# A change to a kernel

A Trainium2 kernel in raw Bass. Each change is traced through the code before it is run; then its result is given, and at the end why.

## The inputs

From the reference program:

~~~python
D_MODEL = 1024
BATCH = 1
SEQ = 512
DEPTH = 2
CHUNK = 64
N_MIXERS = 2
RET_HEADS = 4
RET_DK = D_MODEL // RET_HEADS
RET_DV = 2 * RET_DK
RET_QK = RET_HEADS * RET_DK
RET_VW = RET_HEADS * RET_DV
ROPE_BASE = 10000.0
ATT_HEADS = 16
ATT_DH = D_MODEL // ATT_HEADS
PAST_CHUNKS = 8
BAND_PAST = PAST_CHUNKS * CHUNK
BAND = (PAST_CHUNKS + 1) * CHUNK
MAX_REL = 256
REL_TABLE = MAX_REL + CHUNK
D_FF = 4 * D_MODEL
EPS = 1e-6
DEPTH_2 = 1
HEAD_DIM = 64
A_HEADS = 4
B_HEADS = 4
C_HEADS = 8
C_KV_HEADS = 2
A_W = A_HEADS * HEAD_DIM
B_W = B_HEADS * HEAD_DIM
C_QW = C_HEADS * HEAD_DIM
C_KVW = C_KV_HEADS * HEAD_DIM
N_BRANCH = 3
IN_SIZES = (A_W, A_W, A_W, B_W, B_W, B_W, B_HEADS, C_QW, C_KVW, C_KVW, D_MODEL, D_MODEL, D_MODEL)
IN_COLS = sum(IN_SIZES)
MOBA_BLOCK = 256
MOBA_TOPK = 3
Q_BLOCK = 128
WINDOW = 128
NUM_BUCKETS = 32
MAX_DISTANCE = 4096
D_FF_2 = 2816
CONV_WIDTH = 3
NEG = -1e30
SCALE = HEAD_DIM ** -0.5
_drawn_inputs = setup_inputs
def setup_inputs(seed=0):
    out = dict(first_inputs(seed))
    for name, value in second_inputs(seed + 1).items():
        if name != "x":
            out[name + "_2"] = value
    return out
def setup_inputs(seed=0):
    import zlib
    import numpy as np
    out = dict(_drawn_inputs(seed))
    spreads = {}
    factors = {'ret_gn_g': 4.621,
     'att_rel_bias': 23.024,
     'b_f_2': 22.136,
     'sinks_2': 7.701,
     'conv_b_2': 4.025,
     'mlp_norm_g': 4.037,
     'ln1_2': 3.106,
     'ln2_2': 3.851}
    for name, (base, spread) in spreads.items():
        noise = np.random.default_rng([zlib.crc32(name.encode()), seed]).standard_normal(out[name].shape)
        drawn = base * np.exp(spread * noise) if base else spread * noise
        out[name] = __import__('jax').numpy.asarray(drawn.astype(out[name].dtype))
    for name, factor in factors.items():
        out[name] = (out[name] * factor).astype(out[name].dtype)
    return out
~~~

## The kernel

This version passes the check below. Parts that the changes do not touch are left out, as marked.

~~~python
from contextlib import ExitStack
import numpy as np
import concourse.bass as bass
from concourse import mybir
F32 = mybir.dt.float32
F32R = mybir.dt.float32r
ALU = mybir.AluOpType
ACT = mybir.ActivationFunctionType
P = 128
S = 512
D = 1024
KT = D // P
TT = S // P
# ... lines 14 to 19 left out
RH, RK, RV, CH = 4, 256, 512, 64
# ... lines 21 to 23 left out
HEAD, WINDOW = 64, 128
FF2 = 2816
PAIRS = FF2 // P
GROUPS = [6, 6, 6, 4]
SCALE = HEAD ** -0.5
# ... lines 29 to 34 left out
C_CW = C_GN + RH * RV // P
C_CB = C_CW + 3 * 2 * PAIRS
# ... lines 37 to 44 left out
N_UNITS = U_RET + U_MLP + U_ATT + U_MLP + U_HEADS + U_MERGE + U_WO + U_GLU
P_AT, P_W = [0, 128, 384, 768], [128, 256, 384, 512]
# ... lines 47 to 56 stand in the diff
    def __init__(self, b, a=0, i=None):
        self.b, self.a, self.i = b, a, i
    def __add__(self, n):
        return Lin(self.b + n, self.a, self.i)
    def __sub__(self, n):
        return self + -n
    def __mul__(self, n):
        return Lin(self.b * n, self.a * n, self.i)
    def __floordiv__(self, n):
        assert self.a % n == 0
        return Lin(self.b // n, self.a // n, self.i)
    def __mod__(self, n):
        assert self.a % n == 0
        return self.b % n
    def val(self):
        if not self.a or self.i is None:
            return self.b
        x = self.i if self.a == 1 else self.i * self.a
        return x + self.b if self.b else x
    def fold(self, m):
        return Lin(self.b % m, self.a, self.i)
    def positive(self):
        return self.b > 0 or bool(self.a)
def lin(x):
    return x if isinstance(x, Lin) else Lin(x)
def holder(sem):
    k = [0]
    def hold(eng, *waits):
        counts = [lin(count).val() for _, count in waits]
        counts = [c if isinstance(c, int) else eng.to_reg(c) for c in counts]
        if any(not isinstance(c, int) for c in counts):
            k[0] = k[0] % 16 + 1
            eng.wait_ge(sem, k[0])
        for (of, count), c in zip(waits, counts):
            assert lin(count).b > 0 or not lin(count).a
            if lin(count).positive():
                eng.wait_ge(of, c)
# ... lines 94 to 105 left out
    def step(self, pe=1, t=1):
        self.u, self.pe, self.t = self.u + 1, self.pe + pe, self.t + t
def wait(eng, sem, count):
    count = lin(count)
    assert count.b > 0 or not count.a, count.b
    if count.positive():
        eng.wait_ge(sem, count.val())
def build(nc, stream, x_t, cols, wf, f_bias, sinks, rel_pad, rel_2, c_rope, c_decay, c_sq, c_tri, c_sel,
          c_onehot, c_masked, out):
    strips = nc.dram_tensor("bias_strips", (12, P, STRIP), F32, kind="Internal").ap()
    with ExitStack() as ctx:
        def sb(name, shape, dt=F32):
            return ctx.enter_context(nc.sbuf_tensor(name, shape, dt))
        def sem(name):
            return ctx.enter_context(nc.semaphore(name))
        raw = sb("raw", [P, RING, UNIT])
        h = sb("h", [P, KT, S])
        rbc = sb("rbc", [P, S])
# ... lines 124 to 139 left out
        arena_r = sb("arena_r", [P, 29 * S], F32R)
        colv = sb("colv", [P, N_COLS])
        small = sb("small", [P, 12, 16])
        banks = [ctx.enter_context(nc.psum_tensor(f"bank{n}", [P, S], F32)) for n in range(8)]
        def f_at(tile, n=1):
            return arena[:, tile * S:(tile + n) * S]
        def r_at(tile, n=1):
            return arena_r[:, tile * S:(tile + n) * S]
        def f32(ap):
            return ap.bitcast(F32)
# ... lines 150 to 152 left out
        ms, sd, rcol = small[:, 0, 0:4], small[:, 1, 0:4], small[:, 2, 0:4]
# ... lines 154 to 182 left out
        products_done = sem("products_done")
        tile_read = sem("tile_read")
# ... lines 185 to 231 left out
        class Heads:
            def __init__(self, n):
                self.scores = sem(f"{n}_scores")
# ... lines 235 to 238 left out
                self.probs = sem(f"{n}_probs")
                self.turned = sem(f"{n}_turned")
# ... lines 241 to 246 stand in the diff
                self.bias = [sem(f"{n}_bias0"), sem(f"{n}_bias1")]
        att = Heads("att")
        hyb = Heads("hyb")
        att_v = sem("att_v")
# ... lines 251 to 256 stand in the diff
        wf_h = sem("wf_h")
        wf_l = sem("wf_l")
# ... lines 259 to 309 left out
        af = [f_at(5), f_at(6)]
        bias = [f_at(7), f_at(8)]
        vf = arena[:, 9 * S:17 * S].rearrange("p (a t d) -> p a t d", a=8, t=TT)
        of = [f_at(9 + n) for n in range(KT)]
        sq2 = [f_at(9 + n) for n in range(4)]
        acc2 = f_at(13)
        def pair_tile(pair, a=0, b=P):
            if not pair.a:
                return arena[a:b, (9 + pair.b) * S:(10 + pair.b) * S]
# ... lines 319 to 334 stand in the diff
        ol = [r_at(8 + n) for n in range(KT)]
        gf = [f_at(n) for n in range(3)]
# ... lines 337 to 339 left out
        mg_h = [r_at(16 + n) for n in range(KT)]
        mg_l = [r_at(24 + n) for n in range(5)] + [r_at(n) for n in range(3)]
# ... lines 342 to 348 left out
        def _(sp):
# ... lines 350 to 367 left out
        def _(pe):
            at = Place()
            def mm3(dst, left, right, start, stop, check=True):
                (lh, ll), (rh, rl) = left, right
                kw = {} if check else {"skip_group_check": True}
                pe.matmul(dst, lh, rh, start=start, stop=False, **kw)
                pe.matmul(dst, lh, rl, start=False, stop=False, **kw)
                return pe.matmul(dst, ll, rh, start=False, stop=stop, **kw)
# ... lines 376 to 504 left out
            def mlp(q, n, base):
# ... lines 506 to 509 left out
                with pe.Fori(0, 3) as i:
                    at.enter(i, 16, 16, 16)
                    proj(us, first=[(u_lo, Lin(base, 8, i))])
                    for _ in range(7):
                        proj(us)
                    for _ in range(8):
                        proj()
                    at.leave(3)
                proj(us, first=[(u_lo, base + 24)])
# ... lines 519 to 526 stand in the diff
                    places = [(2, 0), (4, 0), (2, 128), (3, 0)]
                for t, (b, o) in enumerate(places):
# ... lines 529 to 536 stand in the diff
                m.then_inc(sm.scores, 1)
# ... lines 538 to 546 stand in the diff
                        m = pe.transpose(banks[b][:, o + (t - j) * P:o + (t - j) * P + P],
                                         pf[par][:, src:src + P], ident[:, :])
                m.then_inc(sm.turned, 1)
            def weigh(sm, hd, values, kind):
# ... lines 551 to 567 stand in the diff
                    proj()
                if half is not None:
                    two_tiles(attended, (xl_ready, 24) if half == 0 else None)
# ... lines 571 to 602 stand in the diff
            def spread_first():
# ... lines 604 to 611 left out
            for k in range(KT):
                m = mm3(banks[2][0:4, :], (wf_hi[:, k, :], wf_lo[:, k, :]), (x_hi[:, k, :], x_lo[:, k, :]),
                        k == 0, k == KT - 1)
            m.then_inc(f_done, 1)
            wait(pe, tile_read, at.t)
            pe.wait_ge(h_normed, KT)
# ... lines 618 to 627 stand in the diff
                if s == 1:
                    pe.wait_ge(cum_row, 1)
                if s >= 1:
                    hd = s - 1
                    turn(hyb, Lin(hd), hd % 2, "causal" if hd < 8 else "window")
                if s in HYB_UNITS or s in GATE_STEPS:
                    proj()
                if s == -1:
                    pe.wait_ge(f_row_ready, 1)
                    for t in range(TT):
# ... lines 638 to 644 stand in the diff
                              start=True, stop=True).then_inc(cum_bc, 1)
# ... lines 646 to 658 stand in the diff
                    for t in range(TT):
                        m = pe.matmul(banks[5][0:4, t * P:S], flog[:, 4 * t:4 * t + 4], tri_sb[:, 0:S - t * P],
                                      start=(t == 0), stop=(t == TT - 1))
                    m.then_inc(cum_done, 1)
            wait(pe, tile_read, at.t)
# ... lines 664 to 667 left out
            def branches(c):
# ... lines 669 to 675 left out
                m.then_inc(products_done, 1)
# ... lines 677 to 691 left out
            def down(g):
                first_pair = sum(GROUPS[:g])
# ... lines 694 to 718 left out
        def _(act):
            hold = holder(xh_ready)
            at = Place()
            next_split_made = [False]
            def split(ahead=LEAD):
                if next_split_made[0]:
                    next_split_made[0] = False
                    return
                u = at.u + ahead
                if u.a == 0 and u.b >= N_UNITS:
                    return
                wait(act, raw_landed[u % RING], (u // RING + 1) * 16)
                wait(act, products_done, at.pe)
                act.activation(w_hi[:, u % RING, :], raw[:, u % RING, :], ACT.Copy).then_inc(hi_ready, 1)
# ... lines 733 to 858 left out
            def mlp_up(base):
                for j in range(KT):
                    split()
                    at.step()
                    wait(act, u_ready, lin(base) + (j + 1))
                    act.activation(uh[j], uf[j % 2], ACT.Copy).then_inc(u_hi, 1)
# ... lines 865 to 877 left out
            def exps(sm, hd, par, window=False):
                hold(act, (sm.negmax, hd + 1))
                for t in range(TT):
                    a, w = (CP_AT[t], CP_W[t]) if window else (P_AT[t], P_W[t])
                    act.activation(pf[par][:, a:a + w], pf[par][:, a:a + w], ACT.Exp, bias=nm[par][:, t:t + 1],
# ... lines 883 to 907 stand in the diff
                    split()
# ... lines 909 to 930 stand in the diff
                    at.step(1, 0)
                wait(act, products_done, at.pe)
                for t in range(TT):
# ... lines 934 to 952 stand in the diff
            act.wait_ge(gains_made, 1)
# ... lines 954 to 976 stand in the diff
                if s in HYB_UNITS or s in GATE_STEPS:
                    split()
                    at.step()
                if 0 <= s < 16:
                    if s >= 8:
                        par = s % 2
                        act.wait_ge(hyb.negmax, s + 1)
# ... lines 984 to 992 stand in the diff
                if s == 0:
# ... lines 994 to 996 left out
                    act.activation(cum_sb, banks[5][0:4, :], ACT.Copy, scale=-1.0).then_inc(cum_row, 1)
                if s >= 1:
# ... lines 999 to 1006 stand in the diff
            act.wait_ge(hyb.o, 16)
            def merged_hi(c):
                wait(act, merged, c + 1)
                act.activation(mg_h[c.b] if not c.a else arena_r[:, bass.ds((c * S + 16 * S).val(), S)],
                               mf_at(c), ACT.Copy).then_inc(xh_ready, 1)
            split()
            at.step(1, 0)
            for j in range(KT):
                act.activation(oh[j], of[j], ACT.Copy).then_inc(o_hi, 1)
            for c in range(2):
                split()
                at.step(1, 0)
                wait(act, tile_read, at.t)
# ... lines 1020 to 1046 left out
            def his(pair):
                tile = (pair - 1).fold(12)
                hold(act, (s_ready, pair + 1))
                act.activation(sh_all[:, bass.ds(tile.val(), 1), :].rearrange("p a n -> p (a n)"), sf[pair.b % 2],
                               ACT.Copy).then_inc(s_hi, 1)
            def glu_pair(pair, first=False):
                for n in range(2):
# ... lines 1054 to 1057 left out
                    act.activation(cy[2 * (pair.b % 2) + n], cz[2 * (pair.b % 2) + n][:, 2:S + 2], ACT.Identity,
                                   scale=col(k + (C_CW + 2 * 2 * PAIRS)), bias=col(k + C_CB)).then_inc(conv_0, 1)
# ... lines 1060 to 1085 left out
        def _(dve):
            hold = holder(xh_ready)
            at = Place()
            next_split_made = [False]
            def split(ahead=LEAD):
                if next_split_made[0]:
                    next_split_made[0] = False
                    return
                u = at.u + ahead
                if u.a == 0 and u.b >= N_UNITS:
                    return
                wait(dve, hi_ready, u + 1)
                s = u % RING
                dve.tensor_tensor(w_lo[:, s, :], raw[:, s, :], f32(w_hi[:, s, :]), ALU.subtract).then_inc(lo_ready, 1)
# ... lines 1100 to 1261 left out
            def mlp_up(base):
                for j in range(KT):
                    split()
                    at.step()
                    scaled(zf[j % 2]).then_inc(tile_read, 1)
                    wait(dve, tile_read, at.t)
                    dve.scalar_tensor_tensor(uf[j % 2], zf[j % 2], 0.0, zf[j % 2], ALU.max, ALU.mult)\
                        .then_inc(u_ready, 1)
                    wait(dve, u_hi, lin(base) + (j + 1))
                    dve.tensor_tensor(ul[j], uf[j % 2], f32(uh[j]), ALU.subtract).then_inc(u_lo, 1)
# ... lines 1272 to 1285 left out
            def maxima(sm, hd, par, n_bias, kind, sink=None):
                hold(dve, (sm.scores, hd + 1), *([n_bias] if n_bias is not None else []))
                window = kind == "window"
                places = [(2, 0), (2, 128), (3, 0), (3, 256)] if window else [(2, 0), (4, 0), (2, 128), (3, 0)]
                for t, (b, o) in enumerate(places):
# ... lines 1291 to 1297 left out
                    dve.tensor_tensor_reduce(pf[par][:, a:a + w], banks[b][:, o:o + w], bt, 1.0, LOWEST,
                                             ALU.add, ALU.max, mx[par][:, t:t + 1]).then_inc(sm.biased, 1)
                wait(dve, sm.biased, hd * 4 + 4)
                if sink is None:
                    dve.tensor_scalar(nm[par], mx[par], -1.0, None, ALU.mult).then_inc(sm.negmax, 1)
                else:
# ... lines 1304 to 1310 stand in the diff
                    dve.tensor_tensor(pt_l[:, a:a + w], banks[b][:, o:o + w], f32(pt_h[:, a:a + w]),
                                      ALU.subtract).then_inc(sm.turned_lo, 1)
# ... lines 1313 to 1375 stand in the diff
            last_tiles(5, C_BOTH, 1)
            rms(BOTH)
# ... lines 1378 to 1387 stand in the diff
                if kk == 1:
                    dve.wait_ge(first_spread, 1)
                if kk:
                    for j in range(3 * kk - 3, min(3 * kk, KT)):
                        dve.scalar_tensor_tensor(h[:, j, :], h[:, j, :], col(C_FIN + j), banks[3][:, :],
# ... lines 1393 to 1400 stand in the diff
            dve.tensor_scalar(nsink, sink_b, -1.0, None, ALU.mult).then_inc(sink_ready, 1)
            split()
            at.step()
            scaled(hc_f).then_inc(tile_read, 1)
# ... lines 1405 to 1411 stand in the diff
                    if 4 <= s < 8:
# ... lines 1413 to 1415 left out
                    maxima(hyb, Lin(s), s % 2, (hyb.bias[s % 2], BIAS_COUNT[s]) if BIAS_COUNT[s] else None, kind,
                           None if s < 8 else SINK_OF[s - 8])
                if s == 0:
                    dve.wait_ge(f_act, 1)
                    dve.tensor_scalar(fe, fe, 1.0, None, ALU.add).then_inc(f_step, 1)
# ... lines 1421 to 1426 left out
                if 0 <= s < 8:
                    inverse(hyb, Lin(s), s % 2)
                elif 8 <= s < 16:
                    dve.wait_ge(hyb.exp, 4 * s + 4)
                    dve.wait_ge(sink_exp, s - 7)
# ... lines 1432 to 1444 stand in the diff
                                      banks[6][:, 0:16].rearrange("p (t a) -> p t a", t=TT),
                                      fb_b.unsqueeze(1).broadcast_to([P, TT, 4]), ALU.add).then_inc(f_step, 1)
                    dve.wait_ge(f_step, 1)
                    dve.scalar_tensor_tensor(fn, fl, -1.0, fl, ALU.mult, ALU.min).then_inc(f_step, 1)
                if s == 0:
                    dve.wait_ge(f_act, 2)
                    dve.wait_ge(f_step, 4)
                    dve.tensor_tensor(flog, fl, fn, ALU.subtract).then_inc(f_step, 1)
            def merged_lo(c):
                wait(dve, xh_ready, c + (48 + 1))
                if c.a:
                    hi, lo = (arena_r[:, bass.ds((c * S + n * S).val(), S)] for n in (16, 24))
                else:
                    hi, lo = mg_h[c.b], mg_l[c.b]
                dve.tensor_tensor(lo, mf_at(c), f32(hi), ALU.subtract).then_inc(xl_ready, 1)
            def gates(c, between=None):
                for g, b in enumerate((0, 1, 5)):
                    split()
                    at.step(1, 0)
                    wait(dve, products_done, at.pe)
                    dve.tensor_tensor(gf[g], banks[b][:, :], rbc[:, :], ALU.mult).then_inc(gate_read, 1)
                    if between:
                        between(g)
            def branches(c, gate):
                split()
                at.step(1, 0)
                wait(dve, products_done, at.pe)
                wait(dve, merged, c)
                for g in range(3):
                    wait(dve, gate_sig, c * 3 + (g + 1))
                    dve.tensor_tensor(mt[g], banks[2 + g][:, :], gate[g], ALU.mult).then_inc(branch_read, 1)
                wait(dve, branch_read, c * 3 + 3)
                dve.tensor_tensor(mt[3], mt[0], mt[1], ALU.add).then_inc(merge_a, 1)
                wait(dve, merge_a, c + 1)
                dve.tensor_tensor(mf_at(c), mt[3], mt[2], ALU.add).then_inc(merged, 1)
            def o_los(g):
                for j in range(4 * g, min(4 * g + 4, KT)):
                    wait(dve, o_hi, j + 1)
                    dve.tensor_tensor(ol[j], of[j], f32(oh[j]), ALU.subtract).then_inc(o_lo, 1)
# ... lines 1484 to 1506 left out
            def taps(pair, n):
                par = pair.b % 2
# ... lines 1509 to 1514 left out
            def product(pair):
                par = pair.b % 2
# ... lines 1517 to 1567 left out
        def _(pool):
            hold = holder(xh_ready)
# ... lines 1570 to 1671 left out
def rope_tables():
    half = RK // 2
# ... lines 1674 to 1720 left out
    for hd in range(RH):
        for at in (hd * RK, hd * RK + P, D + hd * RK, D + hd * RK + P):
# ... lines 1723 to 1826 left out
~~~

## The check

Each version is built for the chip and then run in the instruction-level simulator with its race detector on. The run must end, and the outputs must be finite and agree with the reference within bounds. A version can fail by a data race, a semaphore race, a deadlock, NaN or inf, wrong values, a read of memory that it has not written, or a refusal by the build. The simulator fills memory that was never written with NaN and refuses most reads of bytes that still belong to an earlier tile. The race detector takes semaphore waits and drains, with what follows from them, as order. Queue order serves between TensorE's matmuls and transposes, except in the row-tile case below; on another engine it does not order a compute instruction's write after an earlier compute instruction's read, whatever the distance. It also counts as data races, when nothing orders them, two engines on one PSUM bank and 32-partition quadrant, reads included; two matmuls from different row tiles of one tiling mode into one bank and quadrant; and two Pool instructions in which different Q7 cores both read or both write the same 16 partitions, the cores being counted from each operand's start partition. A wait on an engine's compute instruction covers its earlier compute instructions. Most reads of SBUF or PSUM bytes last written under another tensor's name are refused, padding included.

## Change 1, to the kernel above

~~~diff
--- before.py
+++ after.py
@@ -47,10 +47,14 @@
 T_AT, T_W = [0, 512, 896, 1152], [512, 384, 256, 128]
 CP_AT, CP_W = [0, 128, 384, 640], [128, 256, 256, 256]
 CT_AT, CT_W = [0, 256, 512, 768], [256, 256, 256, 128]
-HYB_UNITS = {-1: (2, (1, 0)), 0: (3, (1, 1)), 1: (4, (0, 0)), 2: (5, (0, 1)), 3: (6, (1, 0)), 4: (7, (1, 1)),
-             5: (8, (0, 0)), 6: (9, (0, 1)), 7: (10, (1, 0)), 9: (11, (0, 0)), 11: (12, (1, 0))}
+TURNED = [(5, 0), (6, 0), (7, 0), (6, 384)]
+TURNED_WINDOW = [(5, 0), (5, 256), (6, 0), (6, 256)]
+HYB_UNITS = {-1: 0, 0: 1, 1: 0, 2: 1, 3: 0, 4: 1, 5: 0, 6: 1, 7: 0, 9: 0, 11: 0}
+QK_OF = [4, 4, 4, 4, 4, 2, 2, 2]
+QK_LO = [0, 4, 8, 12, 16, 20, 22, 24]
+QK_HI_OF = [6, 6, 6, 6, 6, 2, 2, 2]
+QK_HI = [0, 6, 12, 18, 24, 30, 32, 34]
 GATE_STEPS = {8: 0, 10: 1, 12: 2, 13: 3, 14: 4, 15: 5}
-HYB_TILES = [2, 4, 6, 8, 10, 11, 12, 13]
 SINK_OF = [j + 4 * half for j in range(4) for half in range(2)]
 BIAS_COUNT = [16, 16, 32, 32, None, None, None, None] + [48 + 16 * (n // 2) for n in range(8)]
 class Lin:
@@ -241,6 +245,7 @@
                 self.turned_hi = sem(f"{n}_turned_hi")
                 self.turned_lo = sem(f"{n}_turned_lo")
                 self.pv = sem(f"{n}_pv")
+                self.o_part = sem(f"{n}_o_part")
                 self.o = sem(f"{n}_o")
                 self.qk_hi = sem(f"{n}_qk_hi")
                 self.qk_lo = sem(f"{n}_qk_lo")
@@ -251,6 +256,7 @@
         bias_masked = sem("bias_masked")
         stage_hi = sem("stage_hi")
         stage_lo = sem("stage_lo")
+        zeroed = sem("zeroed")
         hyb_vh = sem("hyb_vh")
         hyb_vl = sem("hyb_vl")
         hc_turned = sem("hc_turned")
@@ -319,16 +325,20 @@
             return arena[a:b, bass.ds((pair * S + 9 * S).val(), S)]
         def mf_at(c):
             return mf[:, c.b, :] if not c.a else arena[:, bass.ds((c * S + 9 * S).val(), S)]
-        ah = [[r_at(2 * n + m) for m in range(2)] for n in range(2)]
-        al = [[r_at(4 + 2 * n + m) for m in range(2)] for n in range(2)]
+        q_st, kh_st, kl_st = [r_at(0), r_at(1)], [r_at(2), r_at(3)], [r_at(4), r_at(5)]
         pt_h, pt_l = arena_r[:, 8 * S:8 * S + 1280], arena_r[:, 8 * S + 1280:8 * S + 2560]
-        vs_h, vs_l = r_at(13), r_at(14)
+        vs = r_at(13, 2).rearrange("p (t n) -> p t n", t=TT)
         ao_h = [r_at(15 + n) for n in range(KT)]
-        ao_l = [r_at(23 + n) for n in range(6)] + [r_at(n) for n in range(2)]
-        hv_h = [r_at(13 + n) for n in range(4)]
-        hv_l = [r_at(17 + n) for n in range(4)]
+        ao_l = [r_at(23 + n) for n in range(6)] + [r_at(6 + n) for n in range(2)]
+        hv = [r_at(13 + 2 * n, 2).rearrange("p (a n) -> p a n", a=4) for n in range(TT)]
         hc_f = f_at(6)
-        hc_h, hc_l = r_at(21), r_at(22)
+        hc = r_at(21, 2).rearrange("p (a n) -> p a n", a=4)
+        def two_heads(ap):
+            return ap.rearrange("p (a d) -> p a d", d=HEAD)
+        def value_hi(tile):
+            return tile.rearrange("p a (h k d) -> p (a h) k d", h=2, k=2)[:, :, 0, :]
+        def value_lo(tile):
+            return tile.rearrange("p a (h k d) -> p (a h) k d", h=2, k=2)[:, :, 1, :]
         f_row = arena[0:4, 13 * S:14 * S]
         tri_sb, cum_sb, sel_sb = f_at(16), arena[0:4, 15 * S:16 * S], arena[0:4, 14 * S:15 * S]
         oh = [r_at(n) for n in range(KT)]
@@ -519,8 +529,7 @@
                 for _ in range(7):
                     proj(us)
             mlp(1, 1, 0)
-            def scores(sm, hd, q, k, half, kind):
-                lo, hi = HEAD * half, HEAD * half + HEAD
+            def scores(sm, hd, half, kind):
                 if kind == "window":
                     places = [(2, 0), (2, 128), (3, 0), (3, 256)]
                 else:
@@ -529,8 +538,10 @@
                     w = (CP_W if kind == "window" else P_W)[t]
                     k0 = (t + 1) * P - w
                     dst = banks[b][:, o:o + w]
-                    m = mm3(dst, (q[0][lo:hi, t * P:t * P + P], q[1][lo:hi, t * P:t * P + P]),
-                        (k[0][lo:hi, k0:k0 + w], k[1][lo:hi, k0:k0 + w]), True, kind != "key", False)
+                    q = q_st[half][:, t * P:t * P + P]
+                    pe.matmul(dst, q, kh_st[half][:, k0:k0 + w], start=True, stop=False, skip_group_check=True)
+                    m = pe.matmul(dst, q, kl_st[half][:, k0:k0 + w], start=False, stop=kind != "key",
+                                  skip_group_check=True)
                     if kind == "key":
                         m = pe.matmul(dst[:, w - P:w], sqr[:, 0, :], sqr[:, 2, :],
                                       start=False, stop=True, skip_group_check=True)
@@ -538,9 +549,11 @@
             def turn(sm, hd, par, kind):
                 window = kind == "window"
                 wait(pe, sm.probs, hd * 4 + 4)
-                wait(pe, sm.o, hd)
-                places = [(5, 0), (5, 256), (6, 0), (6, 256)] if window else [(5, 0), (6, 0), (7, 0), (6, 384)]
-                for j, (b, o) in enumerate(places):
+                places = TURNED_WINDOW if window else TURNED
+                for j in (0, 1, 3, 2):
+                    b, o = places[j]
+                    if b == 7:
+                        wait(pe, sm.o, hd)
                     for t in range(j, min(j + 2, TT) if window else TT):
                         k0 = 0 if not window else (t + 1) * P - CP_W[t]
                         src = (CP_AT if window else P_AT)[t] + j * P - k0
@@ -551,17 +564,20 @@
                 window = kind == "window"
                 ta, tw = (CT_AT, CT_W) if window else (T_AT, T_W)
                 wait(pe, sm.turned_lo, hd * 4 + 4)
+                wait(pe, sm.o, hd)
                 for j in range(TT):
-                    m = mm3(banks[7][:, j * P:j * P + tw[j]], values(j),
-                            (pt_h[:, ta[j]:ta[j] + tw[j]], pt_l[:, ta[j]:ta[j] + tw[j]]),
-                            j == 0, j == TT - 1, False)
+                    dst = banks[7][:, j * P:j * P + tw[j]]
+                    pe.matmul(dst, values(j), pt_h[:, ta[j]:ta[j] + tw[j]], start=j == 0, stop=False,
+                              skip_group_check=True)
+                    m = pe.matmul(dst, values(j), pt_l[:, ta[j]:ta[j] + tw[j]], start=False, stop=j == TT - 1,
+                                  skip_group_check=True)
                 m.then_inc(sm.pv, 1)
-            def staged(j):
-                return vs_h[:, j * P:j * P + P], vs_l[:, j * P:j * P + P]
+            def staged(half):
+                return lambda j: vs[:, j, half * P:half * P + P]
             def attended(k):
                 return ao_h[k], ao_l[k]
             def att_step(s, par, unit=True, late=True, early=True, half=None):
-                head_par, pair_par = par
+                head_par = par
                 if late:
                     turn(att, s - 1, head_par, "chunk")
                 if unit:
@@ -571,32 +587,32 @@
                 if late:
                     if head_par == 0:
                         wait(pe, stage_lo, (s + 1) // 2)
-                    weigh(att, s - 1, staged, "chunk")
+                    weigh(att, s - 1, staged(head_par), "chunk")
                 if early:
-                    wait(pe, att.qk_lo, s + (3 - head_par))
+                    wait(pe, att.qk_lo, s * 2 + 4)
                     wait(pe, att.biased, (s + 1) * 4)
                     if s.b == -1:
                         pe.wait_ge(masks_ready, 1)
                         pe.wait_ge(squares_landed, 16)
                         pe.wait_ge(att_v, 8)
-                    k_of = (ah[pair_par][1], al[pair_par][1])
-                    scores(att, s + 1, (ah[pair_par][0], al[pair_par][0]), k_of, head_par, "chunk")
+                        pe.wait_ge(zeroed, 2)
+                    scores(att, s + 1, head_par, "chunk")
             proj(first=[(xl_ready, 16)], hooks={7: lambda: mean_square(2)})
             proj(hooks={4: lambda: spread_rms(2)})
             for c in range(2):
                 for kk in range(4):
                     token_major(kk, banks_read=(att_v, 0) if c and kk == 0 else None)
-            att_step(Lin(-1), (0, 0), late=False)
-            att_step(Lin(0), (1, 0), late=False)
+            att_step(Lin(-1), 0, late=False)
+            att_step(Lin(0), 1, late=False)
             for j in range(4):
-                att_step(Lin(1 + j), (j % 2, (1 + j // 2) % 2))
+                att_step(Lin(1 + j), j % 2)
             with pe.Fori(0, 2) as i:
                 at.enter(i, 4, 4, 4)
                 for j in range(4):
-                    att_step(Lin(5 + j, 4, i), (j % 2, (1 + j // 2) % 2))
+                    att_step(Lin(5 + j, 4, i), j % 2)
                 at.leave(2)
             for s in range(13, 17):
-                att_step(Lin(s), ((s + 1) % 2, (s + 1) // 2 % 2), unit=False, early=s < 15, half=s - 13)
+                att_step(Lin(s), (s + 1) % 2, unit=False, early=s < 15, half=s - 13)
             for n in range(4):
                 two_tiles(lambda k: attended(4 + k), (xl_ready, 28) if n == 0 else None)
             mlp(4, 3, 32)
@@ -618,10 +634,10 @@
             for t in range(TT):
                 m = pe.transpose(banks[3][:, t * P:t * P + P], hc_f[:, t * P:t * P + P], ident[:, :])
             m.then_inc(hc_turned, 1)
-            def hyb_values(p):
+            def hyb_values(p, half):
                 if p < 4:
-                    return lambda j: (hv_h[j][:, p * P:p * P + P], hv_l[j][:, p * P:p * P + P])
-                return lambda j: (hc_h[:, j * P:j * P + P], hc_l[:, j * P:j * P + P])
+                    return lambda j: hv[j][:, p, half * P:half * P + P]
+                return lambda j: hc[:, j, half * P:half * P + P]
             for s in range(-1, 17):
                 if 4 <= s < 8:
                     pe.wait_ge(cum_bias, s - 3)
@@ -638,7 +654,7 @@
                         m = pe.transpose(banks[6][:, 4 * t:4 * t + 4], f_row[:, t * P:t * P + P], ident[0:4, 0:4])
                     m.then_inc(f_done, 1)
                 if s >= 1:
-                    weigh(hyb, Lin(hd), hyb_values(hd // 2), "causal" if hd < 8 else "window")
+                    weigh(hyb, Lin(hd), hyb_values(hd // 2, hd % 2), "causal" if hd < 8 else "window")
                 if 4 <= s + 1 < 8:
                     wait(pe, hyb.turned_lo, 4 * s)
                     pe.matmul(banks[5][:, :], sel_sb[:, (s - 3) * P:(s - 2) * P], cum_sb[:, :],
@@ -646,13 +662,12 @@
                 if s < 15:
                     hd = s + 1
                     p = hd // 2
-                    wait(pe, hyb.qk_lo, HYB_TILES[p])
+                    wait(pe, hyb.qk_lo, QK_LO[p] + QK_OF[p] * (hd % 2 + 1) // 2)
                     wait(pe, hyb.biased, 4 * hd)
                     if hd == 0:
                         pe.wait_ge(hyb_vl, 5)
-                    kp = p % 2 if p < 4 else 0
-                    scores(hyb, hd, (ah[p % 2][0], al[p % 2][0]), (ah[kp][1], al[kp][1]), hd % 2,
-                           "relative" if hd < 4 else "key" if hd < 8 else "window")
+                        pe.wait_ge(zeroed, 4)
+                    scores(hyb, hd, hd % 2, "relative" if hd < 4 else "key" if hd < 8 else "window")
                 if s == 0:
                     pe.wait_ge(f_step, 5)
                     pe.wait_ge(tri_landed, 32)
@@ -883,25 +898,32 @@
                                    accum_out=sums[par][:, t:t + 1]).then_inc(sm.exp, 1)
             def turned_his(sm, hd, window=False):
                 wait(act, sm.turned, hd + 1)
-                places = [(5, 0), (5, 256), (6, 0), (6, 256)] if window else [(5, 0), (6, 0), (7, 0), (6, 384)]
+                places = TURNED_WINDOW if window else TURNED
                 for j, (b, o) in enumerate(places):
                     a, w = (CT_AT[j], CT_W[j]) if window else (T_AT[j], T_W[j])
                     act.activation(pt_h[:, a:a + w], banks[b][:, o:o + w], ACT.Copy).then_inc(sm.turned_hi, 1)
-            def qk_hi(sm, dst):
-                wait(act, tile_read, at.t)
-                act.activation(dst, af[0], ACT.Copy).then_inc(sm.qk_hi, 1)
+            def q_hi(sm, half):
+                a = HEAD * half
+                act.activation(q_st[half][a:a + HEAD, :], af[0][a:a + HEAD, :], ACT.Copy).then_inc(sm.qk_hi, 1)
+            def k_hi(sm, half):
+                a = HEAD * half
+                for b in (HEAD - a, a):
+                    act.activation(kh_st[half][b:b + HEAD, :], af[1][a:a + HEAD, :], ACT.Copy).then_inc(sm.qk_hi, 1)
+            def o_part(sm, dst, half):
+                lo = HEAD * half
+                act.activation(dst, banks[7][HEAD - lo:2 * HEAD - lo, :], ACT.Copy).then_inc(sm.o_part, 1)
             def out_hi(pair):
                 hold(act, (att.o, pair * 2 + 2))
                 act.activation(ao_h[pair.b] if not pair.a else arena_r[:, bass.ds((pair * S + 15 * S).val(), S)],
                                pair_tile(pair), ACT.Copy).then_inc(xh_ready, 1)
-            def att_step(s, head_par, pair_par, unit_dst=None, late=True, early=True, pair=None, half=False,
-                         ended=None):
+            def att_step(s, head_par, unit=False, late=True, early=True, pair=None, half=False, ended=None,
+                         sets=True):
                 if late:
                     if head_par == 0:
                         hold(act, (att.pv, s - 1))
-                        act.activation(vs_h, pair_tile(pair), ACT.Copy).then_inc(stage_hi, 1)
+                        act.activation(value_hi(vs), two_heads(pair_tile(pair)), ACT.Copy).then_inc(stage_hi, 1)
                     turned_his(att, s - 1)
-                if unit_dst is not None:
+                if unit:
                     split()
                     at.step()
                 if half:
@@ -909,22 +931,26 @@
                     at.step(2, 2)
                 if early:
                     exps(att, s, 1 - head_par)
-                if unit_dst is not None:
-                    qk_hi(att, unit_dst)
+                if sets:
+                    if head_par:
+                        wait(act, tile_read, at.t)
+                    q_hi(att, 1 - head_par)
+                    k_hi(att, 1 - head_par)
                 if ended is not None:
                     out_hi(ended)
                 if late:
                     lo = HEAD * head_par
                     hold(act, (att.pv, s))
-                    act.activation(pair_tile(pair, lo, lo + HEAD), banks[7][lo:lo + HEAD, :], ACT.Copy).then_inc(att.o, 1)
+                    o_part(att, pair_tile(pair, lo, lo + HEAD), head_par)
             root(2)
             keep_rms(2)
-            split()
-            at.step()
-            qk_hi(att, ah[0][0])
-            split()
-            at.step()
-            qk_hi(att, ah[0][1])
+            for _ in range(2):
+                split()
+                at.step()
+            wait(act, tile_read, at.t)
+            for n in range(2):
+                q_hi(att, n)
+                k_hi(att, n)
             for c in range(2):
                 for kk in range(4):
                     split()
@@ -934,19 +960,19 @@
                     act.activation(vf[:, 4 * c:4 * c + 4, t, :],
                                    banks[4 + t][:, :].rearrange("p (a d) -> p a d", a=4), ACT.Copy,
                                    scale=rcol[:, t:t + 1]).then_inc(att_v, 1)
-            att_step(Lin(-1), 0, 0, ah[1][0], late=False, early=False)
-            att_step(Lin(0), 1, 0, ah[1][1], late=False)
+            att_step(Lin(-1), 0, True, late=False, early=False, sets=False)
+            att_step(Lin(0), 1, True, late=False)
             for j in range(4):
-                att_step(Lin(1 + j), j % 2, None, ah[(j // 2) % 2][j % 2], pair=Lin(j // 2))
+                att_step(Lin(1 + j), j % 2, True, pair=Lin(j // 2))
             with act.Fori(0, 2) as i:
                 at.enter(i, 4, 4, 4)
                 for j in range(4):
-                    att_step(Lin(5 + j, 4, i), j % 2, None, ah[(j // 2) % 2][j % 2], pair=Lin(2 + j // 2, 2, i),
+                    att_step(Lin(5 + j, 4, i), j % 2, True, pair=Lin(2 + j // 2, 2, i),
                              ended=Lin(j // 2, 2, i) if j % 2 else None)
                 at.leave(2)
             for s in range(13, 17):
-                att_step(Lin(s), (s + 1) % 2, None, late=True, early=s < 16, pair=Lin((s - 1) // 2), half=True,
-                         ended=Lin(s - 9) if s < 16 else None)
+                att_step(Lin(s), (s + 1) % 2, early=s < 16, pair=Lin((s - 1) // 2), half=True,
+                         ended=Lin(s - 9) if s < 16 else None, sets=s == 13)
             out_hi(Lin(7))
             last_tiles(4, 3, C_MLP1, 2)
             mlp(3, 32)
@@ -954,23 +980,25 @@
             last_tiles(5, BOTH, C_BOTH, 1)
             root(BOTH)
             keep_rms(BOTH)
-            split()
-            at.step()
-            qk_hi(hyb, ah[0][0])
-            split()
-            at.step()
-            qk_hi(hyb, ah[0][1])
+            for _ in range(2):
+                split()
+                at.step()
+            wait(act, tile_read, at.t)
+            for n in range(2):
+                q_hi(hyb, n)
+                k_hi(hyb, n)
             for kk in range(4):
                 split()
                 at.step(1, 0)
             wait(act, products_done, at.pe)
             for t in range(TT):
-                act.activation(hv_h[t], banks[4 + t][:, :], ACT.Copy, scale=rcol[:, t:t + 1]).then_inc(hyb_vh, 1)
+                act.activation(value_hi(hv[t]), two_heads(banks[4 + t][:, :]), ACT.Copy, scale=rcol[:, t:t + 1])\
+                    .then_inc(hyb_vh, 1)
             act.activation(wf_hi[:, :, :], wf_raw[:, :, :], ACT.Copy).then_inc(wf_h, 1)
             split()
             at.step()
             act.wait_ge(hc_turned, 1)
-            act.activation(hc_h, banks[3][:, :], ACT.Copy).then_inc(hyb_vh, 1)
+            act.activation(value_hi(hc), two_heads(banks[3][:, :]), ACT.Copy).then_inc(hyb_vh, 1)
             for s in range(-1, 17):
                 if s >= 1:
                     turned_his(hyb, Lin(s - 1), s - 1 >= 8)
@@ -984,9 +1012,12 @@
                         act.activation(es[par], nm[par], ACT.Exp, bias=sink_b[:, SINK_OF[s - 8]:SINK_OF[s - 8] + 1])\
                             .then_inc(sink_exp, 1)
                     exps(hyb, Lin(s), s % 2, s >= 8)
-                if s in HYB_UNITS:
-                    n, dst = HYB_UNITS[s]
-                    qk_hi(hyb, ah[dst[0]][dst[1]])
+                if 0 <= s < 14:
+                    if not s % 2:
+                        wait(act, tile_read, at.t if s in HYB_UNITS else at.t - 1)
+                    q_hi(hyb, s % 2)
+                    if s < 8:
+                        k_hi(hyb, s % 2)
                 if s == -1:
                     act.wait_ge(f_step, 2)
                     act.activation(fe, fn, ACT.Exp).then_inc(f_act, 1)
@@ -999,8 +1030,7 @@
                     hd = s - 1
                     lo = HEAD * (hd % 2)
                     act.wait_ge(hyb.pv, s)
-                    act.activation(of[hd // 2][lo:lo + HEAD, :], banks[7][lo:lo + HEAD, :], ACT.Copy)\
-                        .then_inc(hyb.o, 1)
+                    o_part(hyb, of[hd // 2][lo:lo + HEAD, :], hd % 2)
                 if 4 <= s + 1 < 8:
                     act.wait_ge(cum_bc, s + 1 - 3)
                     act.activation(bias[(s + 1) % 2], banks[5][:, :], ACT.Copy).then_inc(cum_bias, 1)
@@ -1304,7 +1334,7 @@
                     dve.tensor_scalar(nm[par], mx[par], -1.0, nsink[:, sink:sink + 1], ALU.mult, ALU.min)\
                         .then_inc(sm.negmax, 1)
             def turned_los(sm, hd, window=False):
-                places = [(5, 0), (5, 256), (6, 0), (6, 256)] if window else [(5, 0), (6, 0), (7, 0), (6, 384)]
+                places = TURNED_WINDOW if window else TURNED
                 for j, (b, o) in enumerate(places):
                     a, w = (CT_AT[j], CT_W[j]) if window else (T_AT[j], T_W[j])
                     wait(dve, sm.turned_hi, hd * 4 + ((2, 2, 4, 4) if window else (1, 4, 4, 4))[j])
@@ -1313,63 +1343,97 @@
             def inverse(sm, hd, par):
                 wait(dve, sm.exp, hd * 4 + 4)
                 dve.reciprocal(rinv[par], sums[par]).then_inc(sm.rinv, 1)
-            def qk_tile(sm, n, scale, dst):
-                wait(dve, sm.qk_lo, n)
+            def qk_tile(sm, n, split_before):
+                wait(dve, sm.qk_lo, split_before)
                 wait(dve, products_done, at.pe)
-                dve.scalar_tensor_tensor(af[0], banks[(at.t - 1) % 2][:, :], scale, rbc[:, :], ALU.mult, ALU.mult)\
-                    .then_inc(tile_read, 1)
-                wait(dve, sm.qk_hi, lin(n) + 1)
-                dve.tensor_tensor(dst[1], af[0], f32(dst[0]), ALU.subtract).then_inc(sm.qk_lo, 1)
+                dve.scalar_tensor_tensor(af[n], banks[(at.t - 1) % 2][:, :], (SCALE, 1.0)[n], rbc[:, :],
+                                         ALU.mult, ALU.mult).then_inc(tile_read, 1)
+            def q_lo(sm, half, hi_before):
+                a, b = HEAD * half, HEAD - HEAD * half
+                wait(dve, sm.qk_hi, hi_before + 1)
+                dve.tensor_tensor(q_st[half][b:b + HEAD, :], af[0][a:a + HEAD, :], f32(q_st[half][a:a + HEAD, :]),
+                                  ALU.subtract).then_inc(sm.qk_lo, 1)
+            def k_lo(sm, half, hi_before):
+                a = HEAD * half
+                wait(dve, sm.qk_hi, hi_before + 3)
+                dve.tensor_tensor(kl_st[half][a:a + HEAD, :], af[1][a:a + HEAD, :], f32(kh_st[half][a:a + HEAD, :]),
+                                  ALU.subtract).then_inc(sm.qk_lo, 1)
+            def zero_rows(n):
+                wait(dve, products_done, at.pe)
+                dve.memset(f32(kl_st[0])[HEAD:P, :], 0.0).then_inc(zeroed, 1)
+                dve.memset(f32(kl_st[1])[0:HEAD, :], 0.0).then_inc(zeroed, 1)
+            def o_sum(sm, dst, half):
+                lo = HEAD * half
+                dve.tensor_tensor(dst, banks[7][lo:lo + HEAD, :], dst, ALU.add).then_inc(sm.o, 1)
             def out_lo(pair):
                 wait(dve, xh_ready, pair + (24 + 1))
                 hi, lo = (ao_h[pair.b], ao_l[pair.b]) if not pair.a else (
                     arena_r[:, bass.ds((pair * S + n * S).val(), S)] for n in (15, 23))
                 dve.tensor_tensor(lo, pair_tile(pair), f32(hi), ALU.subtract).then_inc(xl_ready, 1)
-            def att_step(s, head_par, unit=None, late=True, early=True, pair=None, half=None, ended=None):
+            def att_step(s, head_par, unit=False, late=True, early=True, pair=None, half=None, ended=None,
+                         sets=True):
                 if early:
                     hd = s
                     maxima(att, hd, 1 - head_par, (bias_masked, hd + 1), "rel")
                 if late:
                     if head_par == 0:
                         wait(dve, stage_hi, (s + 1) // 2)
-                        dve.tensor_tensor(vs_l, pair_tile(pair), f32(vs_h), ALU.subtract).then_inc(stage_lo, 1)
+                        dve.tensor_tensor(value_lo(vs), two_heads(pair_tile(pair)), f32(value_hi(vs)),
+                                          ALU.subtract).then_inc(stage_lo, 1)
                     turned_los(att, s - 1)
-                if unit is not None or half is not None:
+                if unit or half is not None:
                     split()
                 if early:
                     inverse(att, s, 1 - head_par)
+                if sets and not head_par:
+                    q_lo(att, 1, s * 3 + 3)
+                    k_lo(att, 1, s * 3 + 6)
                 if half is not None:
                     at.u = at.u + 1
                     for c in range(2):
                         at.pe, at.t = at.pe + 1, at.t + 1
                         add_tile(2 * half + c)
-                if unit is not None:
+                if unit:
                     at.step()
-                    qk_tile(att, s + 3, SCALE if unit[1] == 0 else 1.0, (ah[unit[0]][unit[1]], al[unit[0]][unit[1]]))
+                    qk_tile(att, head_par, s * 2 + (4 - 2 * head_par))
+                if sets and head_par:
+                    q_lo(att, 0, s * 3 + 6)
+                    k_lo(att, 0, s * 3 + 6)
                 if ended is not None:
                     out_lo(ended)
+                if late:
+                    lo = HEAD * head_par
+                    hold(dve, (att.o_part, s))
+                    o_sum(att, pair_tile(pair, lo, lo + HEAD), head_par)
+            def first_pair(sm, n):
+                for k in range(2):
+                    split()
+                    at.step()
+                    qk_tile(sm, k, 0)
+                    if k == 0:
+                        zero_rows(n)
+                for half in range(2):
+                    q_lo(sm, half, 3 * half)
+                    k_lo(sm, half, 3 * half)
             rms(2)
             dve.wait_ge(rbc_ready, 3)
-            for n in range(2):
-                split()
-                at.step()
-                qk_tile(att, n, (SCALE, 1.0)[n], (ah[0][n], al[0][n]))
+            first_pair(att, 0)
             for _ in range(8):
                 split()
                 at.step(1, 0)
-            att_step(Lin(-1), 0, (1, 0), late=False, early=False)
-            att_step(Lin(0), 1, (1, 1), late=False)
+            att_step(Lin(-1), 0, True, late=False, early=False, sets=False)
+            att_step(Lin(0), 1, True, late=False)
             for j in range(4):
-                att_step(Lin(1 + j), j % 2, ((j // 2) % 2, j % 2), pair=Lin(j // 2))
+                att_step(Lin(1 + j), j % 2, True, pair=Lin(j // 2))
             with dve.Fori(0, 2) as i:
                 at.enter(i, 4, 4, 4)
                 for j in range(4):
-                    att_step(Lin(5 + j, 4, i), j % 2, ((j // 2) % 2, j % 2), pair=Lin(2 + j // 2, 2, i),
+                    att_step(Lin(5 + j, 4, i), j % 2, True, pair=Lin(2 + j // 2, 2, i),
                              ended=Lin(j // 2, 2, i) if j % 2 else None)
                 at.leave(2)
             for s in range(13, 17):
-                att_step(Lin(s), (s + 1) % 2, None, early=s < 16, pair=Lin((s - 1) // 2), half=s - 13,
-                         ended=Lin(s - 9) if s < 16 else None)
+                att_step(Lin(s), (s + 1) % 2, early=s < 16, pair=Lin((s - 1) // 2), half=s - 13,
+                         ended=Lin(s - 9) if s < 16 else None, sets=s == 13)
             out_lo(Lin(7))
             last_tiles(4, C_MLP1, 2)
             mlp(3, 32)
@@ -1378,10 +1442,7 @@
             dve.wait_ge(rbc_ready, BOTH + 1)
             dve.wait_ge(r_first_ready, 1)
             make_diag(r_first).then_inc(first_diag, 1)
-            for n in range(2):
-                split()
-                at.step()
-                qk_tile(hyb, n, (SCALE, 1.0)[n], (ah[0][n], al[0][n]))
+            first_pair(hyb, 1)
             for kk in range(4):
                 split()
                 at.step(1, 0)
@@ -1393,8 +1454,8 @@
                                                  ALU.mult, ALU.mult).then_inc(h_normed, 1)
             for t in range(TT):
                 wait(dve, hyb_vh, t + 1)
-                dve.scalar_tensor_tensor(hv_l[t], banks[4 + t][:, :], rcol[:, t:t + 1], f32(hv_h[t]),
-                                         ALU.mult, ALU.subtract).then_inc(hyb_vl, 1)
+                dve.scalar_tensor_tensor(value_lo(hv[t]), two_heads(banks[4 + t][:, :]), rcol[:, t:t + 1],
+                                         f32(value_hi(hv[t])), ALU.mult, ALU.subtract).then_inc(hyb_vl, 1)
             dve.wait_ge(wf_h, 1)
             dve.tensor_tensor(wf_lo[:, :, :], wf_raw[:, :, :], f32(wf_hi[:, :, :]), ALU.subtract).then_inc(wf_l, 1)
             dve.wait_ge(small_in, 48)
@@ -1405,7 +1466,8 @@
             dve.wait_ge(f_done, 1)
             dve.tensor_tensor(f_row, banks[2][0:4, :], rbc[0:4, :], ALU.mult).then_inc(f_row_ready, 1)
             dve.wait_ge(hyb_vh, 5)
-            dve.tensor_tensor(hc_l, banks[3][:, :], f32(hc_h), ALU.subtract).then_inc(hyb_vl, 1)
+            dve.tensor_tensor(value_lo(hc), two_heads(banks[3][:, :]), f32(value_hi(hc)), ALU.subtract)\
+                .then_inc(hyb_vl, 1)
             for s in range(-1, 17):
                 if 0 <= s < 16:
                     kind = "rel" if s < 4 else "key" if s < 8 else "window"
@@ -1432,13 +1494,25 @@
                     dve.tensor_tensor(sums2[s % 2], sums[s % 2], es[s % 2], ALU.add).then_inc(sink_sum, 1)
                     dve.wait_ge(sink_sum, s - 7)
                     dve.reciprocal(rinv[s % 2], sums2[s % 2]).then_inc(hyb.rinv, 1)
+                p = s // 2 + 1
+                if 0 <= s < 14 and s % 2:
+                    q_lo(hyb, 1, QK_HI[p] + QK_HI_OF[p] // 2)
+                    if p < 5:
+                        k_lo(hyb, 1, QK_HI[p] + QK_HI_OF[p] // 2)
                 if s in HYB_UNITS:
-                    n, (a, b) = HYB_UNITS[s]
                     at.step()
-                    qk_tile(hyb, n, SCALE if b == 0 else 1.0, (ah[a][b], al[a][b]))
+                    qk_tile(hyb, HYB_UNITS[s], QK_LO[(s + 3) // 2])
+                if 0 <= s < 14 and not s % 2:
+                    q_lo(hyb, 0, QK_HI[p])
+                    if p < 5:
+                        k_lo(hyb, 0, QK_HI[p])
                 if s in GATE_STEPS:
                     at.step()
                     scaled(gate_0[GATE_STEPS[s]]).then_inc(tile_read, 1)
+                if s >= 1:
+                    lo = HEAD * ((s - 1) % 2)
+                    dve.wait_ge(hyb.o_part, s)
+                    o_sum(hyb, of[(s - 1) // 2][lo:lo + HEAD, :], (s - 1) % 2)
                 if s == -1:
                     dve.wait_ge(f_done, 2)
                     dve.tensor_tensor(fl.rearrange("p (t a) -> p t a", t=TT),
~~~

### Trace

1. Hunks in order.
 - Tables: `TURNED`, `TURNED_WINDOW`, `HYB_UNITS`, `QK_LO`, `QK_HI`.
 - New semaphores `o_part` and `zeroed`.
 - Layout: `q_st`, `kh_st`, `kl_st` on r tiles 0 to 5; `vs` on 13 and 14; `hv` on 13 to 20; `hc` on 21 and 22; the last two `ao_l` tiles move to 6 and 7.
 - PE `scores`: two matmuls with K=128 into banks 2 to 4.
 - PE `turn`: order 0, 1, 3, 2, with the `sm.o` wait only before bank 7.
 - PE `weigh`: two matmuls into bank 7 after `sm.o`.
 - PE `att_step` and hybrid: new `qk_lo` counts and `zeroed` waits.
 - ACT: `q_hi`, `k_hi`, `o_part`, interleaved value copies.
 - DVE: `qk_tile` into `af[0]` and `af[1]`, `q_lo`, `k_lo`, `zero_rows`, `o_sum`.

2. Scores algebra. For half 0, `q_st[0]` rows 0:64 hold q hi and rows 64:128 hold q lo. `kh_st[0]` holds k hi in both row halves. `kl_st[0]` holds k lo in 0:64 and zeros in 64:128. The two products give qh·kh + ql·kh + qh·kl, the same three terms as `mm3`. Half 1 mirrors this, with its zeros at 0:64. The zeros are written by the memsets under the arena_r name, and PE waits `zeroed` 2, then 4 in the hybrid. This closes.

3. Values layout. `value_hi` views 4×256 as 8 groups with stride 128, taking the first 64 columns of each. `two_heads` gives 8×64 in order (t, half). `vs[:, j, half*128:+128]` is then hi then lo of that half. Bank 7 rows 0:64 carry the hi product and rows 64:128 the lo product. `o_part` for half 0 copies rows 64:128 into rows 0:64, and `o_sum` adds bank rows 0:64. For half 1 the roles swap and also match. `o_sum` has only one PSUM tensor input, which the Trainium skill's PSUM page allows on VectorE.

4. Does `turn` write banks 5 and 6 too early without the first `sm.o` wait? `weigh` of head hd-1 waited `turned_lo` at 4·hd. Each DVE lo waited the ACT hi, so both readers are finished. In the hybrid, bank 5 is guarded by `cum_bias` for s=4..7 and `cum_row` at s=1. Bank 7 comes last and waits `sm.o`. This closes.

5. Does bank 7 see two engines at once? `o_sum` waits `o_part`, `o_part` waits `pv`, and the next PE write to bank 7 waits `o` from DVE. `out_hi(7)` waits `att.o` 16, reached by the DVE `o_sum` of step 16, which needs only ACT's earlier `o_part`. No cycle appears.

6. Counts of `qk_hi`, which rises 3 per half (one q, two k). First pair: half 0 gives 1, 2, 3 and half 1 gives 4, 5, 6. `first_pair` uses hi_before 0 and 3, so `q_lo` waits 1 and 4 and `k_lo` waits 3 and 6. These are right.

7. Attention steps. Step -1 has `sets=False`. Step 0 has head_par 1: ACT runs `q_hi(att, 0)` giving 7 and `k_hi` giving 8 and 9. DVE runs `q_lo(att, 0, s * 3 + 6)`, which waits 7, and `k_lo(att, 0, s * 3 + 6)`, which waits 9. Both match.

8. Step 1 has head_par 0: ACT runs `q_hi(att, 1)`, increment 10, then `k_hi(att, 1)`, increments 11 and 12. DVE runs `k_lo(att, 1, s * 3 + 6)`, which waits 12, as needed. But `q_lo(att, 1, s * 3 + 3)` passes 6 and `wait(dve, sm.qk_hi, hi_before + 1)` waits 7. That was met by step 0's q hi of the other half. The needed write, `q_st[1][64:128, :]`, is increment 10. Question: does another wait order it?

9. DVE waits before this `q_lo` in step 1:
 - `maxima` waits `scores` 2 and `bias_masked`.
 - `value_lo(vs)` waits `stage_hi` 1.
 - `turned_los` waits `turned_hi` up to 4.
 - `split` waits `hi_ready`.
 - `inverse` waits `exp` 8.

 On ACT, the step 1 order is stage, `turned_his`, `split`, `exps`, then `q_hi`. Every one of those increments comes before `q_hi`. The exp wait therefore reaches only the instruction in front of it. PE's scores for head 1 were issued in step 0, and the bias chain cannot wait for a later ACT copy that nothing signals to it. Nothing printed orders ACT's write of `q_st[1]` rows 64:128 before DVE's read of them. DVE arrives straight after the last exp, while ACT is only starting the copy.

10. First trip: s=5 in the loop. Earlier sets end at 3·(s+2)=21 before step 5; its `q_hi` is increment 22, but the wait is 5·3+3+1=19. Last, s=13: needed 46, waited 43. Every odd step has the same shortfall of 3. The hybrid's s=1 uses `QK_HI[1] + 3`, so it waits 10 where 10 is needed; that side is exact.

11. Reuse of `af[0]`. `qk_lo` rises 2 per half: 4 after the first pair, 5 and 6 at step 0, 7 and 8 at step 1. Step 1 then overwrites `af[0]` after `qk_tile(att, 0, s*2+4)`, a wait for 6. `q_lo(1)`, which read `af[0]`, is 7. `products_done` comes from a projection whose printed dependencies precede that `q_lo`; `split` stands before it. By the check's rule, DVE queue order does not order the write after the read, so this second place is also open. The hybrid waits `QK_LO[(s+3)//2]`, 8 at s=1, and is covered. At step 2, `af[1]` is covered through PE's `sm.o` 1 wait and then `products_done`.

12. PE's `wait(pe, att.qk_lo, s * 2 + 4)` for scores s+1: step 0 needs 4, step 1 needs 6. These agree. `ao_l` on tiles 6 and 7 does not meet tiles 0 to 5 used by q and k.

13. Weighing. The algebra, the bank 7 handoff and the hybrid counts hold. The first fault is the RAW at attention step 1: ACT writes `q_st[1]` while DVE reads it behind a wait already met. It is unordered on every schedule, and the `af[0]` reuse in the same step is a second one. Stale q lo values might follow, but the race detector is expected to report the unordered accesses first.

Verdict before the run: it fails with a data race (chance of passing: 3 in 100).

### Result

The version failed with a data race.

~~~text
RaceCondition: Single-core race (core 0)
READ(arena_r) without proper synchronization with prior op WRITE(arena_r) which is Activation instruction #389, but this READ is only synchronized with Activation instructions through #388.
Prior Instruction I-7944 : ACT Activation out=[dt.float32r@arena_r_set+950784:[[14848, 64], [1, 512]]] in=[dt.float32@arena_set+559616:[[8704, 64], [1, 512]], 0, 1, 0] func=ActivationFunctionType.Copy  update:S[att_qk_hi]++1
Current Instruction I-10467 : DVE TensorTensor wait:S[att_qk_hi]>=7 out=[dt.float32r@arena_r_set+512:[[14848, 64], [1, 512]]] in=[dt.float32@arena_set+559616:[[8704, 64], [1, 512]], dt.float32@arena_r_set+950784:[[14848, 64], [1, 512]]] op=AluOpType.subtract  update:S[att_qk_lo]++1
~~~

## Trying a fix

Step 8 found this: DVE I-10467 waits `att_qk_hi` >= 7, while ACT I-7944, instruction #389, makes increment 10 and DVE is synchronized only through #388. `q_lo` needs base `s * 3 + 6`. Step 11's `af[0]` wait is also short: 6, where the reader is 7.

~~~diff
--- before.py
+++ after.py
@@ -1387,5 +1387,5 @@
                     inverse(att, s, 1 - head_par)
                 if sets and not head_par:
-                    q_lo(att, 1, s * 3 + 3)
+                    q_lo(att, 1, s * 3 + 6)
                     k_lo(att, 1, s * 3 + 6)
                 if half is not None:
@@ -1396,5 +1396,5 @@
                 if unit:
                     at.step()
-                    qk_tile(att, head_par, s * 2 + (4 - 2 * head_par))
+                    qk_tile(att, head_par, s * 2 + (6 - 2 * head_par))
                 if sets and head_par:
                     q_lo(att, 0, s * 3 + 6)
~~~

At s=1 `q_lo` now waits 10, and at s=13 it waits 46, exactly ACT's q copy. `qk_tile` waits 8 at s=1 and 4 at s=-1 and s=0, all made by earlier DVE instructions, so no deadlock arises. The same formula gives the hybrid's `QK_LO` counts. The remaining risk is a further fault behind the first report, in left-out lines or in the new output and value layouts. Chance of passing: 82 in 100.

The patched version passed the check.

The pass confirms both patched waits together; neither hunk ran alone, so the `af[0]` one is unproven, and no chip ran it. The race is cured with the change kept. At odd steps `qk_tile` also waits for `k_lo`, one count past the `af[0]` reader. "The same formula gives the hybrid's `QK_LO` counts" holds only through s=7: at s=9 the table gives 22, the formula 24.

## Why change 1 failed

The rule comes from the check: a read on one engine needs a wait that reaches the other engine's write. Before the change `qk_tile` waited `sm.qk_hi` for `lin(n) + 1`, exactly its own tile's copy, and `sm.qk_lo` for `n` before it reused `af[0]`.

A chip would be harmed by the first: the Trainium skill's architecture overview says engines run in parallel unless a semaphore orders them, so DVE may subtract the high part that the same tile held for the head two before. How often is not run. The `af[0]` gap lies within DVE. The Vector engine page describes a pipeline flush after each op, but adds that a next op that is not held starts earlier. With `k_lo` between the read and the overwrite, it is likely only a checker matter, which was not run.

The trace in hindsight. The verdict of the trace was right, by the real cause. Steps 8 and 9 decided it, and they hold, as does step 10's count of the same shortfall on later odd steps. Step 11's second fault, the `af[0]` overwrite behind a wait for 6, is not named by the message and was not run alone; the patched version does not have it, since it waits 8. Step 11's closing of `af[1]` at step 2 holds through `turn`'s `sm.o` wait before the projection. Step 0 has no `turn`: there the failing version waited 2 before writing `af[1]`, whose last reader signals 4, but `maxima` in that step had already waited for `sm.biased` 4, which DVE instructions after that reader raise, and that covers it. The patch makes that wait 4. Steps 9 and 11 lean on left-out lines, the bias chain and the body of `proj`; the message bears out step 9.

To carry over. When a semaphore's increments per tile change and its waits are written as formulas, count the producer's increments for each parity and compare each wait with the exact increment of the write it guards. A threshold met by the other half's earlier copy does not order the copy that is needed. A wait for that copy's increment or a later one does, and so does another chain of waits that reaches it.
